# A change to a kernel

A Trainium2 kernel in raw Bass. Each change is traced through the code before it is run; then its result is given, and at the end why.

## The inputs

From the reference program:

~~~python
D_MODEL = 1024
BATCH = 1
SEQ = 512
DEPTH = 2
CHUNK = 64
N_MEM = 256
SB_HEADS = 8
SB_HEAD_DIM = 64
SB_WIDTH = SB_HEADS * SB_HEAD_DIM
SB_BLOCK = 128
CV_WIDTH = D_MODEL // 2
CV_KERNEL = 31
SC_WIDTH = D_MODEL // 2
SC_KERNEL = 3
N_BRANCH = 3
OFF_SB = 0
OFF_CV = OFF_SB + 3 * SB_WIDTH
OFF_SC = OFF_CV + 2 * CV_WIDTH
OFF_GATE = OFF_SC + 3 * SC_WIDTH
IN_WIDTH = OFF_GATE + N_BRANCH * D_MODEL
XA_HEADS = 4
XA_HEAD_DIM = D_MODEL // XA_HEADS
PEER_HEADS = 8
N_KEYS = 128
N_EXPERTS = N_KEYS * N_KEYS
PEER_KEY_DIM = 128
PEER_TOPK = 16
PEER_BLOCK = 128
kernel_name = "hybrid_sb_conformer_shortconv_peer_block"
_drawn_inputs = setup_inputs
def setup_inputs(seed: int = 0) -> dict:
    key = jax.random.key(seed)
    ks = jax.random.split(key, 24)
    f32 = jnp.float32
    nrm = lambda k, shape, s: jax.random.normal(k, shape, f32) * s
    gain = lambda k, shape: 1.0 + 0.01 * jax.random.normal(k, shape, f32)
    L, D = DEPTH, D_MODEL
    return {
        "x": jax.random.normal(ks[0], (BATCH, SEQ, D), f32),
        "mem": jax.random.normal(ks[1], (BATCH, N_MEM, D), f32),
        "norm_mix_g": gain(ks[2], (L, D)),
        "w_in": nrm(ks[3], (L, D, IN_WIDTH), D ** -0.5),
        "conv_dw_w": nrm(ks[4], (L, CV_KERNEL, CV_WIDTH), CV_KERNEL ** -0.5),
        "conv_dw_b": nrm(ks[5], (L, CV_WIDTH), 0.01),
        "conv_ln_g": gain(ks[6], (L, CV_WIDTH)),
        "conv_ln_b": nrm(ks[7], (L, CV_WIDTH), 0.01),
        "sc_w": nrm(ks[8], (L, SC_KERNEL, SC_WIDTH), SC_KERNEL ** -0.5),
        "w_branch": nrm(ks[9], (L, N_BRANCH, SB_WIDTH, D), SB_WIDTH ** -0.5),
        "b_gate": nrm(ks[10], (L, N_BRANCH * D), 0.01),
        "w_out": nrm(ks[11], (L, D, D), D ** -0.5),
        "norm_xa_g": gain(ks[12], (L, D)),
        "norm_mem_g": gain(ks[13], (L, D)),
        "xa_wq": nrm(ks[14], (L, D, D), D ** -0.5),
        "xa_wkv": nrm(ks[15], (L, D, 2 * D), D ** -0.5),
        "xa_wo": nrm(ks[16], (L, D, D), D ** -0.5),
        "norm_ffn_g": gain(ks[17], (L, D)),
        "peer_wq": nrm(ks[18], (L, D, PEER_HEADS * 2 * PEER_KEY_DIM), D ** -0.5),
        "peer_keys": nrm(ks[19], (L, PEER_HEADS, 2, N_KEYS, PEER_KEY_DIM), PEER_KEY_DIM ** -0.5),
        "peer_u": nrm(ks[20], (L, N_EXPERTS, D), D ** -0.5),
        "peer_v": nrm(ks[21], (L, N_EXPERTS, D), PEER_HEADS ** -0.5),
        "final_g": gain(ks[22], (D,)),
    }
def setup_inputs(seed=0):
    import zlib
    import numpy as np
    out = dict(_drawn_inputs(seed))
    spreads = {}
    factors = {'conv_ln_g': 3.082,
     'conv_ln_b': 3.306,
     'b_gate': 3.616,
     'norm_xa_g': 5.547,
     'norm_mem_g': 4.755,
     'final_g': 31.926,
     'norm_ffn_g': 3.615}
    for name, (base, spread) in spreads.items():
        noise = np.random.default_rng([zlib.crc32(name.encode()), seed]).standard_normal(out[name].shape)
        drawn = base * np.exp(spread * noise) if base else spread * noise
        out[name] = __import__('jax').numpy.asarray(drawn.astype(out[name].dtype))
    for name, factor in factors.items():
        out[name] = (out[name] * factor).astype(out[name].dtype)
    return out
~~~

## The kernel

This version passes the check below. Parts that the changes do not touch are left out, as marked.

~~~python
from contextlib import ExitStack
import concourse.bass as bass
from concourse import mybir
P = 128
T = 512
D = 1024
KC = D // P
LAYERS = 2
TB = T // P
N_MEM = 256
MB = N_MEM // P
SB_TILES = 4
# ... lines 13 to 17 left out
PH = 8
LISTS = 2 * PH
NK = 128
TOPK = 16
SEL = PH * TOPK
# ... lines 23 to 27 left out
    PAR[_n] = PAR_COLS
    PAR_COLS += _c
GT = P
DT = T - GT
DB = DT // P
FRONT = 12 + 8 + 12
BACK = 8 + 16 + 8 + 8 + 16
GATES = 3 * KC
PAIRS = NK // 2
# ... lines 37 to 48 stand in the diff
SELS = (SEL - SEL_EARLY) // (PAIRS // STEPS)
assert SEL_EARLY % GB == 0 and SELS % GB == 0
USES = FIRST + 4 * PAIRS // 4
G1 = FRONT // 4 + KC
ROUNDED = [KC - 1 + 7 + USES - FIRST] * 3 + [7 + USES - FIRST]
STREAM = 4 * PAIRS
HROWS = 16
ROUNDS = 2 * KC
F32 = mybir.dt.float32
# ... lines 58 to 63 left out
ZW = [T - P * sb for sb in range(TB)]
ZO = [0, 512, 1024, 896]
ZCOLS = sum(ZW)
CONSTS = ("ident", "ones", "negones", "tri", "iota", "negmask", "iota16")
def build_trunk(nc, xT, memT, par_d, const_d, front_d, gates_d, branch_d, back_d, keys_d, expert_d, up_rows, down_rows, outT):
    gate_d = nc.dram_tensor("gate_table", (DB * GROUPS, P, NK, 16), F32, kind="Internal").ap()
    early_d = nc.dram_tensor("early_gelu", (2 * EARLY, P, DT), F32, kind="Internal").ap()
    ctx = ExitStack()
    with ctx:
# ... lines 73 to 97 left out
        E = region(24 * T * 4)
# ... lines 99 to 114 left out
        vtok = place("vtok", F + 24576, [TB, T], F32)
# ... lines 116 to 123 left out
        S = E + 65536 + 4096
# ... lines 125 to 133 left out
        gidx = place("gidx", E + 65536, [SEL], U32)
        gsel = place("gsel", E + 65536 + 512, [SEL], F32)
# ... lines 136 to 139 left out
        picks2 = (place("picks0", S, [SEL], F32), place("picks1", S + 3584, [SEL], F32))
        pick_i = place("pick_i", S + 512, [SEL], U32)
        rank = place("rank", S + 1024, [2, SEL], U32)
        eidx = place("eidx", S + 2048, [3, SEL], F32)
# ... lines 144 to 175 left out
        base_col = small[:, 60:61]
# ... lines 177 to 209 left out
        pick_diff, pick_exp, pick_ready, selT_done, selT_ready = (
            sem(n) for n in ("pick_diff", "pick_exp", "pick_ready", "selT_done", "selT_ready"))
# ... lines 212 to 217 left out
        gt_loaded = [sem(f"gt_loaded{k}") for k in range(2)]
        act_loaded = [sem(f"act_loaded{k}") for k in range(2)]
        xt_turned, xtok_hi, gidx_ready = sem("xt_turned"), sem("xtok_hi"), sem("gidx_ready")
# ... lines 221 to 229 left out
        def _(sp_):
# ... lines 231 to 238 left out
            with eng.Fori(0, LAYERS) as L:
# ... lines 240 to 250 left out
                XB = (BACK - LISTS) // 4
# ... lines 252 to 254 left out
                for s in range(4):
                    feed(s, L, G1 + XB, L * BACK + (s + BACK - LISTS), back_d)
# ... lines 257 to 259 left out
                with eng.Fori(1, LISTS // 4) as i:
                    for s in range(4):
                        feed(s, L, i + (G1 + XB), L * BACK + i * 4 + (s + BACK - LISTS), back_d)
                def stream(n):
                    feed(n % 4, L, FIRST + n // 4, L * STREAM + n, expert_d)
                def store_early(i):
                    for m in range(2):
                        eng.wait_ge(early_ready[m], L * EARLY + (i + 1))
                        eng.dma_start(early_d[2 * i + m], early(i, m)).then_inc(early_stored[2 * (i % 2) + m], 16)
                def store_gates(y):
                    eng.wait_ge(g_copied, L * (DB * P // 4) + (4 * y + 4))
                    eng.dma_start(gate_d[y], gbuf[:, y % 2, :, :]).then_inc(g_stored[y % 2], 16)
                for n in range(4):
                    stream(n)
                for i in range(EARLY):
                    for m in range(2):
                        stream(2 * i + 4 + m)
# ... lines 277 to 283 stand in the diff
                    eng.wait_ge(early_stored[s], (L + 1) * (EARLY // 2 * 16))
                eng.nop(nofuse=True)
                with eng.Fori(0, PAIRS // 2 - 1) as k:
                    for s in range(4):
                        feed(s, L, k + (FIRST + PAIRS // 2 + 1), L * STREAM + k * 4 + (2 * PAIRS + 4 + s), expert_d)
            eng.wait_ge(out_ready, KC)
            eng.dma_start(outT, h[:, :, :]).then_inc(out_stored, 16)
            eng.wait_ge(out_stored, 16)
        @block.gpsimd
        def _(pool):
# ... lines 294 to 302 left out
            def low(s, L, count):
                a, b = SLOT[s], SLOT[s] + 1024
                pool.wait_ge(rounded[s], L * ROUNDED[s] + count)
                eng.tensor_tensor(wlo[:, a:b], raw[:, a:b], whi[:, a:b].bitcast(F32), ALU.subtract).then_inc(split[s], 1)
            def lows(L, n, done):
                with pool.Fori(0, n) as i:
                    for s in range(4):
                        low(s, L, i + ((KC - 1 if s < 3 else 0) + done + 1))
            with pool.Fori(0, LAYERS) as L:
# ... lines 312 to 317 left out
                with pool.Fori(1, KC) as i:
                    for s in range(3):
                        low(s, L, i)
# ... lines 321 to 329 left out
                def up_row(e):
                    if e >= GB:
                        pool.wait_ge(dot_done, L * SEL + (e - GB + 1))
                    pool.nop(nofuse=True)
                    eng.indirect_dma_start(ubuf[:, e % GB, :, :].rearrange("p a b -> p (a b)"), None, up_rows,
                                           bass.IndirectOffsetOnAxis(ap=gidx[:, e:e + 1], axis=0)).then_inc(u_loaded[e % GB], 16)
                def down_row(e):
                    if e >= GB:
                        pool.wait_ge(axpy_done, L * SEL + (e - GB + 1))
                    pool.nop(nofuse=True)
                    eng.indirect_dma_start(vbuf[:, e % GB, :, :].rearrange("p a b -> p (a b)"), None, down_rows,
                                           bass.IndirectOffsetOnAxis(ap=gidx[:, e:e + 1], axis=0)).then_inc(v_loaded[e % GB], 16)
                pool.wait_ge(gidx_ready, L + 1)
                for e in range(GB):
                    up_row(e)
# ... lines 345 to 351 stand in the diff
                            up_row(e + GB)
                    for e in old:
                        if e + GB < SEL:
                            down_row(e + GB)
                    old = new
        @block.scalar
        def _(act):
            A = nc.scalar.activation
# ... lines 360 to 362 left out
            def round_panel(s, L, use):
                act.wait_ge(loaded[s], (L * USES + use + 1) * 16)
                A(whi[:, SLOT[s]:SLOT[s] + 1024], raw[:, SLOT[s]:SLOT[s] + 1024], ACT.Copy).then_inc(rounded[s], 1)
            def norm(L, k, src, w, hi, final=None):
                for c in range(KC):
# ... lines 368 to 371 left out
                    A(sq[:, c % 2, 0:w], src(c), ACT.Square).then_inc(sq_ready, 1)
                act.wait_ge(sq_used, L * NORMS + (k + 1) * KC)
                A(std[:, 0:w], ps[:, 7, 0:w], ACT.Sqrt, scale=1.0 / D, bias=eps6).then_inc(std_ready, 1)
                for c in range(KC if hi is not None else 0):
                    act.wait_ge(xf_ready, L * NORMS + k * KC + c + 1)
                    A(hi[:, c, :], xf[:, c % 2, 0:w], ACT.Copy).then_inc(xhi_ready, 1)
            def load_gates(j, q, y0=0, y1=DB * GROUPS):
                at = act.snap(j * (2 * STEPS) + QUAD * q)
                act.dma_start(gtile[q % 2][:, y0:y1, :, :], gate_d[y0:y1, :, bass.ds(at, QUAD), :].rearrange("h p a t -> p h a t")).then_inc(gt_loaded[q % 2], 16)
            def gates_stored(L, n):
                for s in range(2):
                    act.wait_ge(g_stored[s], (L * (DB * GROUPS // 2) + n) * 16)
                act.nop(nofuse=True)
# ... lines 385 to 389 left out
            with act.Fori(0, LAYERS) as L:
                act.wait_ge(par_loaded, (L + 1) * 16)
                norm(L, 0, lambda c: h[:, c, :], T, xhi, L * KC)
                for i in range(12):
                    panel(i % 4, L, i // 4)
                    A((qT, kT, vT)[i // 4][:, i % 4, :], ps[:, i % 4, :], ACT.Copy, scale=0.125 if i < 4 else 1.0).then_inc(qkv_copied, 1)
                for b in range(TB):
                    act.wait_ge(vt_done, L * TB + b + 1)
                    A(vtok[:, b, :], ps[:, 4 + b, :], ACT.Copy).then_inc(vt_copied, 1)
                def cv(ct):
# ... lines 400 to 402 left out
                    A(xf[:, ct % 2, :], ps[:, n % 4, :], ACT.Sigmoid).then_inc(cv_sig, 1)
                def sc_copy(ct):
# ... lines 405 to 407 left out
                    A(sc_c[:, :], ps[:, n % 4, :], ACT.Copy).then_inc(sc_copied, 1)
                def sc_hi(ct):
                    act.wait_ge(sc_y, L * SB_TILES + ct + 1)
                    A(bhi[:, 8 + ct, :], yt[:, ct % 2, :], ACT.Copy).then_inc(shi_ready, 1)
                for hd in range(SB_HEADS):
                    n = L * SB_HEADS + hd + 1
                    act.wait_ge(z_done, n)
                    A(soft[:, :], zps[:, 0:ZCOLS], ACT.Abs)
                    act.drain()
                    A(soft[:, :], soft[:, :], ACT.Exp, scale=-1.0)
                    act.drain()
                    A(soft[:, :], soft[:, :], ACT.Ln, bias=1.0).then_inc(ln_ready, 1)
                    act.wait_ge(c_done, n)
                    A(soft[:, :], zps[:, 0:ZCOLS], ACT.Exp).then_inc(a_ready, 1)
# ... lines 422 to 427 left out
                    if hd % 2:
                        act.wait_ge(y_done, n)
                        A(bhi[:, hd // 2, :], ps[:, 7, :], ACT.Copy).then_inc(yhi_ready, 1)
# ... lines 431 to 433 left out
                for ct in range(SB_TILES):
# ... lines 435 to 437 left out
                    A(sq[:, ct % 2, :], conv[:, ct, :], ACT.Square).then_inc(dsq_ready, 1)
                act.wait_ge(var_done, (L + 1) * SB_TILES)
                A(std[:, :], ps[:, 7, :], ACT.Sqrt, scale=1.0 / (SB_TILES * P), bias=eps5).then_inc(ln_std, 1)
                for ct in range(SB_TILES):
# ... lines 442 to 444 left out
                    A(bhi[:, 4 + ct, :], conv[:, ct, :], ACT.Copy).then_inc(chi_ready, 1)
                for dt in range(KC):
                    act.wait_ge(mlo_ready, L * KC + dt)
                    for b in range(3):
                        panel(b, L, FRONT // 4 + dt)
                        A(sg[:, b, :], ps[:, b if dt else GATE_BANK0[b], :], ACT.Sigmoid, bias=pc("bg", b * KC + dt)).then_inc(gate_sig, 1)
# ... lines 451 to 458 left out
                for i in range(16):
                    panel(i % 4, L, base + i // 4)
                    A((xkT if i < 8 else xvT)[:, i % 8, :], ps[:, i % 8, 0:N_MEM], ACT.Copy).then_inc(kv_copied, 1)
                    if i >= 8:
                        round_panel(i % 4, L, base + i // 4 + 1)
                def xq_copy(i):
                    panel(i % 4, L, base + 4 + i // 4)
                    A(xqT[:, i, :], ps[:, 2 + i % 2, :], ACT.Copy, scale=XA_DH ** -0.5).then_inc(xq_copied, 1)
                    round_panel(i % 4, L, base + 4 + i // 4 + 1)
                def xv_copy():
                    for m in range(MB):
                        act.wait_ge(xvt_done, L * MB + m + 1)
                        A(xv[:, m, :], ps[:, 4 + 2 * m:6 + 2 * m, :].rearrange("p a b -> p (a b)"), ACT.Copy).then_inc(xvt_copied, 1)
                def xs_exps(hd):
                    act.wait_ge(xs_neg, L * XA_HEADS + hd + 1)
                    for tb in range(TB):
                        a = 8 + 4 * (hd % 2) + tb
                        A(prob[:, hd % 2, tb * N_MEM:(tb + 1) * N_MEM],
                          ps[:, tb // 2, (tb % 2) * N_MEM:(tb % 2 + 1) * N_MEM],
                          ACT.Exp, bias=small[:, a:a + 1], accum_out=small[:, a + 8:a + 9]).then_inc(xs_exp, 1)
                def xt_copies(hd):
                    act.wait_ge(xo_done, L * (XA_HEADS * 2) + hd * 2)
                    for m in range(MB):
                        act.wait_ge(xt_done, L * (XA_HEADS * MB) + hd * MB + m + 1)
                        A(probT[:, m, :], ps[:, 4 + m, :], ACT.Copy).then_inc(xt_copied, 1)
                def xo_copies(hd):
                    for c in range(2):
                        act.wait_ge(xo_done, L * (XA_HEADS * 2) + hd * 2 + c + 1)
                        A(ohi[:, 2 * hd + c, :], ps[:, 6 + c, :], ACT.Copy).then_inc(xohi_ready, 1)
# ... lines 488 to 510 left out
                for l in range(LISTS):
                    panel(l % 4, L, base + 8 + l // 4)
                    if l >= 2:
                        act.wait_ge(score_done, L * LISTS + l - 1)
                    A(pqT[:, l % 2, :], ps[:, l % 4, :], ACT.Copy).then_inc(pq_copied, 1)
                    round_panel(l % 4, L, base + 8 + l // 4 + 1)
                act.wait_ge(xt_turned, L * 2 + 1)
                A(xtok, ps[:, 0:2, :].rearrange("p a (b n) -> p (a b) n", n=GT), ACT.Copy).then_inc(xtok_hi, 1)
                def early_pair(i, sels=()):
                    for m in range(2):
                        if m:
                            for e in sels:
                                coef(e)
                        n = 2 * i + m
                        panel(n % 4, L, FIRST + n // 4)
                        act.wait_ge(early_stored[n % 4], (L * (EARLY // 2) + i // 2) * 16)
# ... lines 527 to 534 stand in the diff
                def row_copies(b, k):
                    y = b * GROUPS + k // 2
                    if k % 2 == 0:
                        act.wait_ge(g_stored[y % 2], (L * (DB * GROUPS // 2) + y // 2) * 16)
                    for q in range(2 * k, 2 * k + 2):
                        act.wait_ge(rows_free, (L * DB + b) * P + (4 * q + 4 + HROWS))
                        A(gbuf[:, y % 2, :, 4 * (q % 4):4 * (q % 4) + 4], ps[:, q % 4, :].rearrange("p (t n) -> p n t", t=4), ACT.Copy).then_inc(g_copied, 1)
                def shares(b, k):
                    act.wait_ge(hot_ready, L * (DB * HALVES) + b * HALVES + k + 1)
                    for t in range(8 * k, 8 * k + 8):
                        A(onehot1[:, t % HROWS, :], onehot1[:, t % HROWS, :], ACT.Copy, scale=selT[:, 2, t:t + 1]).then_inc(rows_ready, 1)
                def coef(e, j=0):
                    act.wait_ge(dot_done, L * SEL + j * SELS + (e + 1))
                    A(gelu_col(e), dot_col(e), ACT.Gelu)
# ... lines 549 to 591 stand in the diff
                        for m in range(2):
                            s = 2 * (r % 2) + m
                            if not (first and r < 2):
                                panel(s, L, j * (STEPS // 2) + (FIRST + PAIRS // 2 + r // 2 - 1))
                                round_panel(s, L, j * (STEPS // 2) + (FIRST + PAIRS // 2 + r // 2))
                        act.wait_ge(w_ready, L * PAIRS + j * STEPS + (r + 1))
                        A(eh[:, r % 2, :, :], weighted[:, :, :], ACT.Copy).then_inc(eh_ready, 1)
                        if first and r == 2:
                            for m in range(4):
                                act.wait_ge(early_stored[m], (L + 1) * (EARLY // 2 * 16))
# ... lines 602 to 604 left out
                        if r % 4 == 3 and (not last or r + 5 < STEPS):
                            load_gates(j, r // 4 + 2)
                        while e < SEL_EARLY + SELS * (r + 1) // STEPS:
# ... lines 608 to 610 left out
                with act.Fori(1, PAIRS // STEPS - 1) as j:
                    steps(j, False, False)
                steps(L * 0 + (PAIRS // STEPS - 1), False, True)
                for half in range(2):
                    for tb in range(2):
                        act.wait_ge(down_done, L * (2 * DB - 1) + half * DB + tb + 1)
                        A(accd[:, tb, half * T:(half + 1) * T], ps[:, acc_bank(tb, half), :], ACT.Copy).then_inc(acc_out, 1)
            norm(LAYERS, 0, lambda c: h[:, c, :], T, None, LAYERS * KC)
        @block.vector
        def _(dve):
            V = nc.vector
            TT, TS, STT = V.tensor_tensor, V.tensor_scalar, V.scalar_tensor_tensor
# ... lines 623 to 625 left out
            def low(n):
                s = n % 4
                a = SLOT[s]
                dve.wait_ge(rounded[s], L * ROUNDED[s] + ((KC - 1 if s < 3 else 0) + 7 + n // 4 + 1))
                TT(wlo[:, a:a + 1024], raw[:, a:a + 1024], whi[:, a:a + 1024].bitcast(F32), ALU.subtract).then_inc(split[s], 1)
# ... lines 631 to 633 left out
            def norm(L, k, src, w, g, lo, hi):
# ... lines 635 to 637 left out
                def low(c):
                    dve.wait_ge(xhi_ready, L * NORMS + k * KC + c + 1)
                    TT(lo[:, c, :], xf[:, c % 2, 0:w], hi[:, c, :].bitcast(F32), ALU.subtract).then_inc(xlo_ready, 1)
                for c in range(KC):
                    if c >= 2:
                        drain()
                    STT(out=xf[:, c % 2, 0:w], in0=src(c), scalar=pc(g, c), in1=std[:, 0:w], op0=ALU.mult, op1=ALU.mult).then_inc(xf_ready, 1)
                    if c:
                        low(c - 1)
                low(KC - 1)
# ... lines 648 to 652 left out
            V.memset(base_col, 0.0)
# ... lines 654 to 658 left out
            with dve.Fori(0, LAYERS) as L:
# ... lines 660 to 665 left out
                def cv(ct):
                    dve.wait_ge(cv_sig, L * SB_TILES + ct + 1)
                    TT(upad[:, ct, 30:30 + T], ps[:, (2 * ct) % 4, :], xf[:, ct % 2, :], ALU.mult).then_inc(cv_u, 1)
# ... lines 669 to 678 left out
                def sc(ct):
# ... lines 680 to 682 left out
                    TT(cpad[:, 2:2 + T], ps[:, x0 % 4, :], sc_c[:, :], ALU.mult).then_inc(sc_cx, 1)
# ... lines 684 to 689 left out
                    TT(yt[:, ct % 2, :], ps[:, b0 % 4, :], sc_o[:, :], ALU.mult).then_inc(sc_y, 1)
# ... lines 691 to 693 left out
                for hd in range(SB_HEADS):
                    dve.wait_ge(ln_ready, L * SB_HEADS + hd + 1)
                    STT(out=sp[:, :], in0=zps[:, 0:ZCOLS], scalar=0.0, in1=soft[:, :], op0=ALU.max, op1=ALU.add).then_inc(sp_ready, 1)
# ... lines 697 to 716 left out
                for ct in range(SB_TILES):
                    STT(out=conv[:, ct, :], in0=ps[:, 6, :], scalar=-1.0 / (SB_TILES * P), in1=conv[:, ct, :],
                        op0=ALU.mult, op1=ALU.add).then_inc(dev_ready, 1)
# ... lines 720 to 722 left out
                for ct in range(SB_TILES):
                    TT(conv[:, ct, :], conv[:, ct, :], std[:, :], ALU.mult).then_inc(ln_scaled, 1)
# ... lines 725 to 728 left out
                def merge(dt, order, last, bank=(3, 4, 5)):
                    for n, b in enumerate(order):
# ... lines 731 to 735 left out
                        TT(sg[:, b, :], ps[:, bank[b], :], sg[:, b, :], ALU.mult).then_inc(br_used, 1)
                        if n:
                            drain()
                            TT(sg[:, 0, :], sg[:, 0, :], sg[:, b, :], ALU.add)
# ... lines 740 to 747 left out
                def residual(use, part=range(KC)):
                    for i in part:
                        panel(i % 4, L, use + i // 4)
                        TT(h[:, i, :], h[:, i, :], ps[:, i % 4, :], ALU.add).then_inc(h_ready, 1)
# ... lines 752 to 757 left out
                def softmax(hd):
# ... lines 759 to 762 left out
                    TS(small[:, a:a + 4], small[:, a + 16:a + 20], -1.0, None, ALU.mult).then_inc(xs_neg, 1)
                    dve.wait_ge(xs_exp, (L * XA_HEADS + hd + 1) * TB)
                    V.reciprocal(small[:, a + 24:a + 28], small[:, a + 8:a + 12])
                    drain()
                    for tb in range(TB):
                        TS(prob[:, hd % 2, tb * N_MEM:(tb + 1) * N_MEM], prob[:, hd % 2, tb * N_MEM:(tb + 1) * N_MEM],
                           small[:, a + 24 + tb:a + 25 + tb], None, ALU.mult).then_inc(xs_norm, 1)
                for hd in range(XA_HEADS + 1):
                    if hd < XA_HEADS:
                        softmax(hd)
                    if hd:
                        for c in range(2 * hd - 2, 2 * hd):
                            dve.wait_ge(xohi_ready, L * KC + c + 1)
                            TT(olo[:, c, :], ps[:, 6 + c % 2, :], ohi[:, c, :].bitcast(F32), ALU.subtract).then_inc(xolo_ready, 1)
# ... lines 777 to 783 stand in the diff
                        a, z = slice(hd * TOPK, hd * TOPK + 8), slice(hd * TOPK + 8, (hd + 1) * TOPK)
                        c3 = cand[:, hd, :].rearrange("p (i j) -> p i j", i=TOPK)
                        TT(c3, vals[:, t, 2 * hd, :].unsqueeze(2).to_broadcast([P, TOPK, TOPK]),
                           vals[:, t, 2 * hd + 1, :].unsqueeze(1).to_broadcast([P, TOPK, TOPK]), ALU.add)
                        drain()
                        V.max(picks[:, a], cand[:, hd, :])
                        drain()
                        V.max_index(pick_i[:, a], picks[:, a], cand[:, hd, :])
                        V.match_replace(cand[:, hd, :], picks[:, a], cand[:, hd, :], NEG)
                        drain()
                        V.max(picks[:, z], cand[:, hd, :])
                        drain()
                        V.max_index(pick_i[:, z], picks[:, z], cand[:, hd, :])
                        return
                    two = slice(k // 4 * 2 * TOPK, (k // 4 * 2 + 2) * TOPK)
                    l4 = lookup[:, :, :, :].rearrange("p q (h k) j -> p q h k j", h=2)
                    i4 = inds[:, t, k // 4 * 4:k // 4 * 4 + 4, :].rearrange("p (h q) j -> p q h j", q=2)
                    def chosen(q):
                        TT(l4[:, q], l4[:, q], i4[:, q].unsqueeze(2).to_broadcast([P, 2, TOPK, TOPK]), ALU.mult)
                    if k % 4 == 2:
                        TS(rank[:, 0, two], pick_i[:, two], 4, None, ALU.logical_shift_right)
                        TS(rank[:, 1, two], pick_i[:, two], TOPK - 1, None, ALU.bitwise_and)
                        drain()
                        TT(lookup[:, :, :, :], rank[:, :, two].unsqueeze(3).to_broadcast([P, 2, 2 * TOPK, TOPK]),
                           cst("iota16", TOPK).unsqueeze(1).unsqueeze(1).to_broadcast([P, 2, 2 * TOPK, TOPK]), ALU.is_equal)
                        drain()
                        chosen(0)
                    else:
                        chosen(1)
# ... lines 813 to 825 stand in the diff
                    drain()
                    return TT(out.rearrange("p (h k) -> p h k", k=TOPK), p3,
                              small[:, 40:48].unsqueeze(2).to_broadcast([P, PH, TOPK]), ALU.mult)
                for l in range(LISTS):
                    hold(score_done, L * LISTS + l + 1)
                    scores = [ps[:, 4 + l % 4, tb * NK:(tb + 1) * NK] for tb in range(TB)]
                    for tb in range(TB):
                        V.max(vals[:, tb, l, 0:8], scores[tb])
                    drain()
                    for tb in range(TB):
                        V.match_replace(rest[:, tb, :], vals[:, tb, l, 0:8], scores[tb], NEG)
                    for tb in range(TB):
                        V.max_index(inds[:, tb, l, 0:8], vals[:, tb, l, 0:8], scores[tb]).then_inc(score_used, 1)
                    drain()
                    for tb in range(TB):
                        V.max(vals[:, tb, l, 8:16], rest[:, tb, :])
                    drain()
                    for tb in range(TB):
                        V.max_index(inds[:, tb, l, 8:16], vals[:, tb, l, 8:16], rest[:, tb, :])
# ... lines 845 to 852 stand in the diff
                                           op0=ALU.mult, op1=ALU.add, accum_out=dot_col(e)).then_inc(dot_done, 1)
                def axpy(e):
# ... lines 855 to 885 stand in the diff
                    for q, hot in ((1, onehot2), (0, onehot1)):
                        ins = TT(hot[:, at:at + 8, :], selT[:, q, 8 * k:8 * k + 8].unsqueeze(2).to_broadcast([P, 8, NK]),
                                 cst("iota").unsqueeze(1).to_broadcast([P, 8, NK]), ALU.is_equal)
                    ins.then_inc(hot_ready, 1)
                def axpys(sels):
                    for n, x in enumerate(sels):
# ... lines 892 to 898 stand in the diff
                    low(2 * i + 1)
                    hold(selT_ready, L * DB + b + 1)
                    for k in range(HALVES):
# ... lines 902 to 927 stand in the diff
                    hold(early_stored[m], (L + 1) * (EARLY // 2 * 16))
                for r in range(PAIRS):
# ... lines 930 to 936 stand in the diff
                    for x in new:
                        dot(x)
                    low(2 * PAIRS + 2 * r)
                    dve.wait_ge(eh_ready, L * PAIRS + r + 1)
                    TT(el[:, k, :, :], weighted[:, :, :], eh[:, k, :, :].bitcast(F32), ALU.subtract).then_inc(el_ready, 1)
                    low(2 * PAIRS + 2 * r + 1)
                    axpys(old)
                    old, e = new, new.stop
                drain()
                axpys(old)
                for half in range(2):
                    if half:
                        panel(3, L, USES - 1)
                    else:
                        dve.wait_ge(down_done, L * (2 * DB - 1) + 3)
                    V.tensor_copy(accd[:, 2, half * T:(half + 1) * T], ps[:, acc_bank(2, half), :]).then_inc(acc_out2, 1)
                for c in range(KC):
                    dve.wait_ge(acc_turned, L * KC + c + 1)
                    TT(h[:, c, :], h[:, c, :], ps[:, OUT_BANK[c], :], ALU.add).then_inc(h_final, 1)
# ... lines 956 to 958 left out
            for c in range(KC):
                STT(out=h[:, c, :], in0=h[:, c, :], scalar=pc("fin_g", c), in1=std[:, :], op0=ALU.mult, op1=ALU.mult).then_inc(out_ready, 1)
        @block.tensor
        def _(pe):
# ... lines 963 to 982 left out
            with pe.Fori(0, LAYERS) as L:
# ... lines 984 to 991 left out
                for b in range(TB):
# ... lines 993 to 995 left out
                pe.wait_ge(vt_copied, (L + 1) * TB)
# ... lines 997 to 1085 left out
                def xa_scores(hd):
                    pe.wait_ge(xs_exp, (L * XA_HEADS + hd) * TB)
# ... lines 1088 to 1093 left out
                def xa_turn(hd):
                    pe.wait_ge(xs_norm, (L * XA_HEADS + hd + 1) * TB)
# ... lines 1096 to 1154 left out
                def query(l):
                    if l >= 4:
                        pe.wait_ge(pq_copied, L * LISTS + l - 3)
                    linear(l % 4, L, G1 + 10 + l // 4, ps[:, l % 4, :], xhi, xlo, each=None if l else (xlo_ready, L * NORMS + 3 * KC))
                def score(l):
                    pe.wait_ge(pq_copied, L * LISTS + l + 1)
                    if l >= 4:
                        pe.wait_ge(score_used, (L * LISTS + l - 3) * TB)
                    for tb in range(TB):
                        ins = MM(ps[:, 4 + l % 4, tb * NK:(tb + 1) * NK], pqT[:, l % 2, tb * P:(tb + 1) * P], keys[:, l, :], start=True, stop=True)
                    ins.then_inc(score_done, 1)
                query(0)
                for l in range(1, LISTS):
                    query(l)
                    score(l - 1)
                score(LISTS - 1)
# ... lines 1171 to 1174 left out
                def early_pair(i, parity, use):
                    for m in range(2):
                        pe.wait_ge(early_ready[m], L * EARLY + i)
                        linear(2 * parity + m, L, FIRST + use, ps[:, 4 + m, 0:DT], xhi, xlo, t0=GT)
                def turn(t):
                    pe.wait_ge(pick_ready, L * DB + t)
                    for q in range(3):
                        ins = TR(ps[:, 6, q * P:(q + 1) * P], eidx[:, q, :], cst("ident"))
                    ins.then_inc(selT_done, 1)
                pe.wait_ge(score_used, L * (LISTS * TB) + (LISTS - 2) * TB)
                pe.nop(nofuse=True)
                with pe.Fori(0, LEAD // 2 - 1) as i:
                    for k in range(2):
                        early_pair(i * 2 + k, k, i)
                early_pair(LEAD - 2, 0, LEAD // 2 - 1)
                turn(1)
                early_pair(LEAD - 1, 1, LEAD // 2 - 1)
                for b in range(DB):
                    at = LEAD + b * BLOCK
                    with pe.Fori(0, GROUPS) as g:
                        for half in range(2):
                            early_pair(g * 2 + (at + half), (at + half) % 2, g + (at + half) // 2)
                            for k in range(8 * half, 8 * half + 8):
                                if k == 0:
                                    pe.wait_ge(g_copied, (L * DB + b) * (P // 4) + g * 4)
                                pe.wait_ge(rows_ready, (L * DB + b) * P + g * 16 + (k + 1))
                                MM(ps[:, k // 4, (k % 4) * NK:(k % 4 + 1) * NK], onehot2[:, k % HROWS, :], onehot1[:, k % HROWS, :],
                                   start=True, stop=True).then_inc(rows_free, 1)
# ... lines 1203 to 1209 stand in the diff
                pe.nop(nofuse=True)
                def down(r, parity, use, first=False, last=False):
                    pe.wait_ge(el_ready, L * PAIRS + r + 1)
                    for m in range(2):
                        s = 2 * parity + m
                        pe.wait_ge(split[s], L * USES + use + (FIRST + PAIRS // 2 + 1))
                        for half in range(2):
                            a = SLOT[s] + half * T
                            for tb in range(DB):
# ... lines 1219 to 1222 left out
                                if last and m and (half, tb) != (1, DB - 1):
# ... lines 1224 to 1227 left out
                with pe.Fori(1, PAIRS // 2 - 1) as j:
                    for k in range(2):
                        down(j * 2 + k, k, j)
                down(L * 0 + PAIRS - 2, 0, L * 0 + PAIRS // 2 - 1)
                down(L * 0 + PAIRS - 1, 1, L * 0 + PAIRS // 2 - 1, last=True)
                pe.wait_ge(axpy_done, (L + 1) * SEL)
                for c in range(KC):
# ... lines 1235 to 1239 left out
                    for t in range(TB):
# ... lines 1241 to 1243 left out
def kernel(**inputs):
# ... lines 1245 to 1247 left out
    a = {k: np.ascontiguousarray(v) for k, v in inputs.items()}
# ... lines 1249 to 1268 left out
    low = (i[:, None] >= i[None, :]).astype(np.float32)
    const = np.concatenate([
        np.eye(P, dtype=np.float32), np.ones((P, P), np.float32), -np.ones((P, P), np.float32),
        -low, np.tile(i, (P, 1)), low * np.float32(-1e30), np.tile(i[:TOPK], (P, 1))], axis=1)
    L = LAYERS
    u_v = rows(a["peer_u"].transpose(0, 2, 1)), a["peer_v"].reshape(L, NK, P, D)
# ... lines 1275 to 1299 left out
~~~

## The check

Each version is built for the chip and then run in the instruction-level simulator with its race detector on. The run must end, and the outputs must be finite and agree with the reference within bounds. A version can fail by a data race, a semaphore race, a deadlock, NaN or inf, wrong values, a read of memory that it has not written, or a refusal by the build. The simulator fills memory that was never written with NaN and refuses most reads of bytes that still belong to an earlier tile.

## Change 1, to the kernel above

~~~diff
--- before.py
+++ after.py
@@ -37,12 +37,18 @@
 FIRST = FRONT // 4 + KC + BACK // 4
 GROUPS = P // 16
 HALVES = 2 * GROUPS
-LEAD = 12
+LEAD = 6
 BLOCK = HALVES + 1
 EARLY = PAIRS
-assert LEAD + DB * BLOCK + 1 == EARLY
-SELS_OF = (1, 1, 2)
-SEL_EARLY = sum(SELS_OF) * HALVES
+TRAIL = EARLY - LEAD - DB * BLOCK
+assert LEAD % 2 == 0 and TRAIL > 0
+def spread(n, items):
+    return [n * (k + 1) // items - n * k // items for k in range(items)]
+SELS_OF = [0] * 10 + [1] * 6 + spread(22, HALVES) + spread(26, HALVES) + spread(10, TRAIL + 1)
+SEL_EARLY = sum(SELS_OF)
+FIRST_SEL = [sum(SELS_OF[:k]) for k in range(len(SELS_OF) + 1)]
+SLOT_OF = (0, 1, 1, 0)
+TURN_OF = (1, 0, 2, 3)
 GB = 4
 QUAD = 8
 STEPS = 16
@@ -277,7 +283,7 @@
                     if i:
                         store_early(i - 1)
                     b, k = divmod(i - LEAD - 3, BLOCK)
-                    if i >= LEAD + 3 and k < HALVES and k % 2 == 0:
+                    if i >= LEAD + 3 and b < DB and k < HALVES and k % 2 == 0:
                         store_gates(b * GROUPS + k // 2)
                 store_early(EARLY - 1)
                 for s in range(4):
@@ -345,7 +351,7 @@
                 for e in range(GB):
                     down_row(e)
                 old = range(0)
-                for count in [n for n in SELS_OF for _ in range(HALVES)] + [(SEL - SEL_EARLY) // PAIRS] * PAIRS + [0]:
+                for count in SELS_OF + [(SEL - SEL_EARLY) // PAIRS] * PAIRS + [0]:
                     new = range(old.stop, old.stop + count)
                     for e in new:
                         if e + GB < SEL:
@@ -527,8 +533,8 @@
                         A(early(i, m), ps[:, 4 + m, 0:DT], ACT.Gelu).then_inc(early_ready[m], 1)
                         round_panel(n % 4, L, FIRST + n // 4 + 1)
                 def pick_weights(t):
-                    act.wait_ge(pick_diff, L * TB + t + 1)
-                    A(picks2[t % 2][:, :], picks2[t % 2][:, :], ACT.Exp).then_inc(pick_exp, 1)
+                    act.wait_ge(pick_diff, L * TB + TURN_OF.index(t) + 1)
+                    A(picks2[SLOT_OF[t]][:, :], picks2[SLOT_OF[t]][:, :], ACT.Exp).then_inc(pick_exp, 1)
                 def pick_turn(t):
                     act.wait_ge(selT_done, L * DB + t)
                     A(selT[:, :, :].rearrange("p a b -> p (a b)"), ps[:, 6, 0:3 * P], ACT.Copy).then_inc(selT_ready, 1)
@@ -549,43 +555,42 @@
                     act.drain()
                     at = act.snap(j * SELS + (L * 0 + e))
                     A(coef_col(e), gelu_col(e), ACT.Copy, scale=gsel[:, bass.ds(at, 1)]).then_inc(coef_ready, 1)
+                def sels(item):
+                    return range(FIRST_SEL[item], FIRST_SEL[item + 1])
                 for i in range(LEAD):
                     early_pair(i)
-                    if i == 2 or i == LEAD - 3:
-                        pick_weights(int(i > 2))
+                    if i == LEAD - 3:
+                        pick_weights(1)
                     if i == LEAD - 2:
                         pick_turn(1)
-                e = 0
                 for b in range(DB):
                     i = LEAD + b * BLOCK
                     shares(b, 0)
-                    for _ in range(SELS_OF[b]):
+                    for e in sels(b * HALVES):
                         coef(e)
-                        e += 1
                     for k in range(HALVES):
-                        new = range(e, e + SELS_OF[b]) if k + 1 < HALVES else range(e, e)
-                        early_pair(i + k, new)
-                        e = new.stop
+                        early_pair(i + k, sels(b * HALVES + k + 1) if k + 1 < HALVES else ())
                         row_copies(b, k)
                         if k + 1 < HALVES:
                             shares(b, k + 1)
+                        if b == 0 and k == 8:
+                            pick_weights(0)
                         if k == HALVES - 2 and b + 1 < DB:
                             pick_weights(b + 2)
                         if b == DB - 1 and k == 4:
                             gates_stored(L, 8)
                             load_gates(L * 0, 0, 0, 16)
-                    early_pair(i + HALVES)
                     if b + 1 < DB:
+                        early_pair(i + HALVES)
                         pick_turn(b + 2)
-                    else:
-                        gates_stored(L, 11)
-                        load_gates(L * 0, 0, 16, 22)
+                for k in range(TRAIL + 1):
+                    early_pair(EARLY - TRAIL - 1 + k, sels(DB * HALVES + k))
+                    if k == 1:
                         gates_stored(L, 12)
-                        load_gates(L * 0, 0, 22, 24)
+                        load_gates(L * 0, 0, 16, 24)
                         load_acts(L * 0, 0)
                         load_gates(L * 0, 1)
                         load_acts(L * 0, 1)
-                        early_pair(i + HALVES + 1)
                 def steps(j, first, last):
                     e = SEL_EARLY
                     for r in range(STEPS):
@@ -777,7 +782,7 @@
                 residual(FRONT // 4 + KC + 8)
                 norm(L, 3, lambda c: h[:, c, :], T, "ffn_g", xlo, xhi)
                 def pick(t, k):
-                    picks = picks2[t % 2]
+                    picks = picks2[SLOT_OF[t]]
                     drain()
                     if k % 4 < 2:
                         hd = k // 4 * 2 + k % 4
@@ -813,13 +818,13 @@
                         drain()
                         V.tensor_reduce(eidx[:, 0:2, two], lookup[:, :, :, :], AX.X, ALU.add)
                 def pick_gaps(t):
-                    p3 = picks2[t % 2][:, :].rearrange("p (h k) -> p h k", k=TOPK)
+                    p3 = picks2[SLOT_OF[t]][:, :].rearrange("p (h k) -> p h k", k=TOPK)
                     V.tensor_copy(small[:, 40:48], p3[:, :, 0])
                     drain()
                     TT(p3, p3, small[:, 40:48].unsqueeze(2).to_broadcast([P, PH, TOPK]), ALU.subtract).then_inc(pick_diff, 1)
                 def pick_shares(t, out):
-                    p3 = picks2[t % 2][:, :].rearrange("p (h k) -> p h k", k=TOPK)
-                    dve.wait_ge(pick_exp, L * TB + t + 1)
+                    p3 = picks2[SLOT_OF[t]][:, :].rearrange("p (h k) -> p h k", k=TOPK)
+                    dve.wait_ge(pick_exp, L * TB + TURN_OF.index(t) + 1)
                     V.tensor_reduce(small[:, 48:56], p3, AX.X, ALU.add)
                     drain()
                     V.reciprocal(small[:, 40:48], small[:, 48:56])
@@ -845,8 +850,6 @@
                     if l >= LISTS - 4:
                         low(l - (LISTS - 4))
                     drain()
-                    if 4 <= l < 12:
-                        pick(0, l - 4)
                 def dot(e):
                     dve.wait_ge(u_loaded[e % GB], (L * (SEL // GB) + e // GB + 1) * 16)
                     V.tensor_tensor_reduce(out=ubuf[:, e % GB, :, :], in0=ubuf[:, e % GB, :, :], in1=xtok, scale=1.0, scalar=0.0,
@@ -855,31 +858,29 @@
                     dve.wait_ge(v_loaded[e % GB], (L * (SEL // GB) + e // GB + 1) * 16)
                     dve.wait_ge(coef_ready, L * SEL + e + 1)
                     STT(out=acc, in0=vbuf[:, e % GB, :, :], scalar=coef_col(e), in1=acc, op0=ALU.mult, op1=ALU.add).then_inc(axpy_done, 1)
-                n = 0
-                for t, k in [(0, k) for k in range(LISTS // 2, HALVES)] + [(1, k) for k in range(HALVES)]:
-                    pick(t, k)
-                    n += 1
-                    if (t, k) == (0, HALVES - 1):
+                for k in range(HALVES):
+                    pick(1, k)
+                    if k == 3:
                         drain()
-                        STT(out=eidx[:, 2, :], in0=eidx[:, 0, :], scalar=float(NK), in1=eidx[:, 1, :], op0=ALU.mult, op1=ALU.add)
-                        pick_gaps(0)
-                        drain()
-                        TS(gidx[:, :], eidx[:, 2, :], base_col, None, ALU.add).then_inc(gidx_ready, 1)
-                        drain()
-                        TS(base_col, base_col, float(NK * NK), None, ALU.add)
                         dve.wait_ge(xtok_hi, L + 1)
                         dve.wait_ge(xt_turned, L * 2 + 2)
                         TT(xtok, xtok, ps[:, 2:4, :].rearrange("p a (b n) -> p (a b) n", n=GT), ALU.add)
                         V.memset(acc, 0.0)
-                    if (t, k) == (1, HALVES - 1):
+                    if k == HALVES - 1:
                         drain()
                         pick_gaps(1)
-                    if n * (LEAD - 2) // 24 > (n - 1) * (LEAD - 2) // 24:
-                        low(2 * (n * (LEAD - 2) // 24 + 1))
-                        low(2 * (n * (LEAD - 2) // 24 + 1) + 1)
-                    if n == 12:
-                        pick_shares(0, gsel[:, :])
+                    if (k + 1) * (LEAD - 2) // HALVES > k * (LEAD - 2) // HALVES:
+                        low(2 * ((k + 1) * (LEAD - 2) // HALVES + 1))
+                        low(2 * ((k + 1) * (LEAD - 2) // HALVES + 1) + 1)
                 pick_shares(1, eidx[:, 2, :]).then_inc(pick_ready, 1)
+                def row_numbers():
+                    drain()
+                    STT(out=eidx[:, 2, :], in0=eidx[:, 0, :], scalar=float(NK), in1=eidx[:, 1, :], op0=ALU.mult, op1=ALU.add)
+                    pick_gaps(0)
+                    drain()
+                    TS(gidx[:, :], eidx[:, 2, :], base_col, None, ALU.add).then_inc(gidx_ready, 1)
+                    drain()
+                    TS(base_col, base_col, float(NK * NK), None, ALU.add)
                 def onehots(b, k):
                     at = 8 * k % HROWS
                     dve.wait_ge(rows_free, (L * DB + b) * P + (8 * k + 8))
@@ -892,7 +893,8 @@
                         if n:
                             drain()
                         axpy(x)
-                e, old = 0, range(0)
+                PIECES = ([(0, k) for k in range(HALVES)] + [(2, k) for k in range(HALVES)], [(3, k) for k in range(HALVES)], [])
+                old = range(0)
                 for b in range(DB):
                     i = LEAD + b * BLOCK
                     low(2 * i)
@@ -902,26 +904,37 @@
                         if k:
                             low(2 * (i + k))
                         onehots(b, k)
-                        new = range(e, e + SELS_OF[b])
+                        new = range(FIRST_SEL[b * HALVES + k], FIRST_SEL[b * HALVES + k + 1])
                         for x in new:
                             dot(x)
                         if k:
                             low(2 * (i + k) + 1)
                         axpys(old)
-                        old, e = new, new.stop
-                        if b + 1 < DB:
-                            pick(b + 2, k)
-                        else:
-                            drain()
+                        old = new
+                        n = len(PIECES[b]) // HALVES
+                        for t, p in PIECES[b][n * k:n * (k + 1)]:
+                            pick(t, p)
+                            if (t, p) == (0, HALVES - 1):
+                                row_numbers()
+                        if b == 0 and k == 9:
+                            pick_shares(0, gsel[:, :])
+                        drain()
                     if b + 1 < DB:
-                        drain()
                         pick_gaps(b + 2)
-                    low(2 * (i + HALVES))
-                    low(2 * (i + HALVES) + 1)
-                    if b + 1 < DB:
+                        low(2 * (i + HALVES))
+                        low(2 * (i + HALVES) + 1)
                         pick_shares(b + 2, eidx[:, 2, :]).then_inc(pick_ready, 1)
-                for m in range(2):
-                    low(2 * (EARLY - 1) + m)
+                for k in range(TRAIL + 1):
+                    i = EARLY - TRAIL - 1 + k
+                    new = range(FIRST_SEL[DB * HALVES + k], FIRST_SEL[DB * HALVES + k + 1])
+                    low(2 * i)
+                    for x in new:
+                        dot(x)
+                    low(2 * i + 1)
+                    axpys(old)
+                    old = new
+                    drain()
+                e = SEL_EARLY
                 def by_group(x):
                     return x.rearrange("p m (h t) -> p m h t", t=16)
                 for m in range(2):
@@ -930,7 +943,7 @@
                     k, q = r % 2, r // 4 % 2
                     drain()
                     dve.wait_ge(act_loaded[k], (L * (PAIRS // 2) + r // 2 + 1) * 16)
-                    dve.wait_ge(gt_loaded[q], (L * (PAIRS // 8 + 2 * (1 - q)) + (2 * (1 - q) + r // 8 + 1)) * 16)
+                    dve.wait_ge(gt_loaded[q], (L * (PAIRS // 8 + (1 - q)) + ((1 - q) + r // 8 + 1)) * 16)
                     TT(by_group(weighted[:, :, :]), by_group(act_e[:, k, :, :]),
                        gtile[q][:, :, 2 * (r % 4):2 * (r % 4) + 2, :].rearrange("p h m t -> p m h t"), ALU.mult).then_inc(w_ready, 1)
                     new = range(e, SEL_EARLY + (SEL - SEL_EARLY) * (r + 1) // PAIRS)
@@ -1203,7 +1216,8 @@
                     early_pair(at + HALVES, at % 2, (at + HALVES) // 2)
                     if b + 1 < DB:
                         turn(b + 2)
-                early_pair(EARLY - 1, 1, EARLY // 2 - 1)
+                for i in range(EARLY - TRAIL, EARLY):
+                    early_pair(i, i % 2, i // 2)
                 pe.wait_ge(g_copied, (L + 1) * (DB * P // 4))
                 for m in range(2):
                     pe.wait_ge(early_ready[m], (L + 1) * EARLY)
~~~

### Trace

1. Hunks in order.
 - Constants: `LEAD` 6, `TRAIL`, a list `SELS_OF`, `FIRST_SEL`, `SLOT_OF`, `TURN_OF`.
 - Sync: a `b < DB` guard on `store_gates`.
 - Pool: gather counts come from the list.
 - Scalar: `pick_weights` thresholds and slots, `sels(item)`, a new place for `pick_weights(0)`, and a trail loop with merged gate loads (`gtile`, `act_e`).
 - Vector: `picks2` slots. `pick(0, …)` leaves the list loop and the lead for block 0. `row_numbers` writes `eidx`, `gidx`, `base_col`. There is a trail loop, and the `gt_loaded` threshold changes.
 - Tensor: trailing pairs 57..63.

2. Constants. PAIRS=64, HALVES=16, BLOCK=17, so TRAIL = 64-6-51 = 7. The list has 10+6+16+16+8 = 56 entries and sums to 6+22+26+10 = 64. `SEL_EARLY` stays 64 and SELS = 64/4 = 16, so both asserts on GB=4 hold. No entry exceeds 2, which was also the largest before, so any ring behind `dot_col` or `coef_col` sees no wider window.

3. Sync. `i - 9` gives b=0,k=0 at i=9 and b=2,k=14 at i=57; i=60..63 would give b=3, which the guard removes. Stores y=0..23 are all issued. At i=57 the wait needs `row_copies(2,15)`, which follows scalar pair 55. Streams up to pair 59 are already fed, so the scalar queue is not starved by this wait.

4. Pool. It waits `gidx_ready` and fills 4 rows of each kind. It then follows the list: `up_row(e+4)` after `dot_done`, and `down_row` for `old` after `axpy_done`. Vector runs the same order: dots of new, axpys of old. Zero entries give `range(0,0)`. The last trail range is carried as `old` into the first step on both queues. That gives 56+64+1 entries against 48+8 items, 64 steps and the final `axpys(old)`. The counts close.

5. Lead, tensor. `Fori(0, 2)` runs pairs 0..3, then pair 4, `turn(1)`, pair 5. Vector lows: the list loop covers pairs 0,1. (k+1)*4//16 rises at k=3,7,11,15 and gives pairs 2,3,4,5. Is there a cycle at k=15? `pick_gaps(1)` comes before the low of pair 5. Scalar rounds pair 5 inside `early_pair(3)` and only then runs `pick_weights(1)`. `pick_shares(1)` waits for it and signals `pick_ready`. Scalar pair 4 depends on tensor pair 4, which precedes `turn(1)`. No cycle.

6. At k=3 vector waits `xt_turned` 2 and `xtok_hi`. Tensor's early pairs start later in its program, and pairs 0,1 are already split. Its read of banks 2,3 precedes `onehots`; the matmuls into those banks wait `rows_ready`, which depends on `hot_ready` from later vector work. That closes the bank question.

7. Pick semaphores. `pick_gaps` runs in order 1,0,2,3, and `TURN_OF.index` maps t=0→1, 1→0, 2→2, 3→3. Scalar calls `pick_weights` at pair 3 (t=1), at b=0,k=8 (t=0), at k=14 (t=2), and at b=1,k=14 (t=3). The order is the same, four per layer, matching `L*TB`.

8. Block 0. PIECES[0] has 32 entries, two per item. (0,15) falls at k=7, so `row_numbers` runs there. Scalar waits for its `pick_diff` after k=8, and vector waits for `pick_exp` at k=9. Scalar reaches it after `shares(0,9)`, which needs `hot_ready` for k=9; `onehots(0,9)` is issued earlier in the same item. `row_copies(0,8)` needs rows_free 88, i.e. 72 matmuls, halves 0..8, already shared. Its `g_stored[0]` wait needs y=2 stored, which sync does at i=13 after half 5. No cycle.

9. First selection. `SELS_OF[:10]` is zero, so the first dot is in item 10. Scalar's first `coef(0)` waits `dot_done`, an increment that follows `pick_shares(0, gsel)` of item 9 and the item's closing `drain()`. `gsel` is written before it is read.

10. Scalar at k=14: `early_pair(20, sels(15))` waits dots of vector item 15. `onehots(0,15)` needs 112 matmuls (halves 0..13), all shared by then. Vector then does axpys of item 14, whose coefs were issued in pair 19, finishes (2,15), and runs `pick_gaps(2)`, which frees `pick_weights(2)`.

11. Buffers. Slot 1: t=1 is finished by `pick_shares(1)` before t=2 writes at b=0,k=8. Slot 0: t=0 is finished at k=9 and t=3 starts in block 1. `eidx` was read by `turn(1)`; `hold(selT_ready, …)` stands before block 0's picks. `row_numbers` reads `eidx` rows 0,1 behind a drain and finishes before t=2 first reduces into them at k=9. `small[:, 40:48]` is written by `pick_gaps(0)` after `pick_shares(1)`; `pick_gaps` and `pick_shares` drain between write and read. The Trainium skill's Vector engine page says same-engine read-after-write needs such separation; `row_numbers` has a drain before each dependent op, `base_col` included.

12. Do `vals[:, 0]` and `inds[:, 0]` survive until k=7? Their placements are left out. Blocks 2,3 of the same tensors already had to live past this point, beside the one-hot, gather and gate buffers. `acc` is now cleared before the t=0 picks; its address is not shown. No printed line shows an overlap.

13. `gidx` rewrite in layer 1: every axpy and dot of layer 0 waited for its gather, so the index reads ended.

14. Trail. Pairs are 56..63 on scalar, vector and tensor (tensor does 56 in its block). At k=0 scalar's coefs wait dots that follow only `low(112)`, rounded in pair 54. At k=1 axpys use coefs of pair 56. At k=7 `low(127)` is rounded in pair 61. Parities: at=23, half 0 gives parity 1, use g+11, the right slot.

15. Gate loads. `gtile[0]` gets one extra load per layer: threshold q=0 is L*9+(r//8+2), q=1 is L*8+(r//8+1). Eight ordinary loads plus one extra fit. `gates_stored(L,12)` precedes the 16..24 load. Its last store comes at sync i=57, with `row_copies(2,15)` already done. `load_acts` moves from after pair 62 to after pair 57; it presumably reads the first pairs, though its body is left out. The scalar pair-57 wait on `early_stored` covers slots 2,3 to 28 stores, and pair 56 the other two. All picks and one-hot matmuls are finished, so `gtile[1]` gets no new rival in the printed code.

16. Weighing: the riskiest new access is scalar's read of `gsel` in `coef(0)`, closed by `dot_done` from item 10 after `pick_shares(0, gsel)` in item 9. What remains open is hidden aliasing of the t=0 lists and the hidden body of `load_acts`. No printed wait fails, so the forecast is a pass.

Verdict before the run: it passes the check (chance of passing: 82 in 100).

### Result

The version passed the check.

## Why change 1 passed

A near version deadlocked:

~~~text
DeadlockException: Deadlock detected!
simulate(): machine quiescent with 7 timeline(s) still parked — deadlock:
  Core 0: DVE waits for ACT, ACT waits for DVE.
  The program has branches, so an instruction said to be still to come may never run.
  Core 0: DVE is stuck at I-11209 (TensorTensor, kernel.py:947): gt_loaded0 (Sem197) is 32 and must be >= 48. ACT I-6296 (DMACopy, kernel.py:386) adds 16 on each pass of its loop, and ACT is stuck in that loop at I-6930; 6 more instructions would add to it.
[cut]
~~~

From that version to this one:

~~~diff
--- before.py
+++ after.py
@@ -944,5 +944,5 @@
                     drain()
                     dve.wait_ge(act_loaded[k], (L * (PAIRS // 2) + r // 2 + 1) * 16)
-                    dve.wait_ge(gt_loaded[q], (L * (PAIRS // 8 + 2 * (1 - q)) + (2 * (1 - q) + r // 8 + 1)) * 16)
+                    dve.wait_ge(gt_loaded[q], (L * (PAIRS // 8 + (1 - q)) + ((1 - q) + r // 8 + 1)) * 16)
                     TT(by_group(weighted[:, :, :]), by_group(act_e[:, k, :, :]),
                        gtile[q][:, :, 2 * (r % 4):2 * (r % 4) + 2, :].rearrange("p h m t -> p m h t"), ALU.mult).then_inc(w_ready, 1)
~~~

The gate-load count could most easily have broken. The change replaces the loads `16, 22` and `22, 24` with one `load_gates(L * 0, 0, 16, 24)`. `gtile[0]` is therefore first filled by two DMAs (0..16 and 16..24) instead of three, each adding 16 to `gt_loaded[0]`. At layer 0, r = 0, the new wait is (0*9 + 1 + 0 + 1)*16 = 32, exactly what both loads give. With eight r//8 groups a layer, q = 0 gets 8 + 1 = 9 loads and q = 1 gets 8, which is `PAIRS // 8 + (1 - q)`.

The near version kept `2 * (1 - q)`, so its first wait is (2 + 0 + 1)*16 = 48. The message reports `gt_loaded0` at 32 needing 48. Vector cannot issue `w_ready`, and scalar's next `gtile[0]` load sits behind scalar work that waits for vector, likely `w_ready`; for ACT the message names the loop and the stuck instruction, I-6930, but not the semaphore it waits for.

The deciding rule is in code and message: a threshold must not exceed the increments that can be issued before its wait is met. The Trainium skill's DMA page adds that only the full 16 means the data has landed, so 32 also proves that both pieces landed in this layer.

The trace in hindsight. The forecast was right. Step 15 decided it: it recounted "threshold q=0 is L*9+(r//8+2)" and nine loads a layer, which is exactly where the near version failed at 48 against 32. Step 16 ranked the `gsel` read as riskiest rather than this count, though it closed both. Step 12 rested on left-out placements, and step 15 called the body of `load_acts` presumed. The pass settles both for the simulator's run only; the chip is not run.

To carry over. When a change merges or splits DMAs that feed one semaphore, recount the increments before the first wait and per loop pass, and check both the threshold's offset and its per-layer stride.
